# A change to a kernel

A Trainium2 kernel in raw Bass for eight cores. Each change is traced through the code before it is run; then its result is given, and at the end why.

## The inputs

From the reference program:

~~~python
D_MODEL = 1024
BATCH = 1
SEQ = 1024
DEPTH = 1
N_MIXERS = 2
N_CONV_LAYERS = (DEPTH + N_MIXERS - 1) // N_MIXERS
N_ATTN_LAYERS = DEPTH // N_MIXERS
CONV_KERNEL = 31
CONV_EXPAND = 2
HEAD_DIM = 128
HEADS_PER_GROUP = D_MODEL // HEAD_DIM
DILATED_GROUPS = ((128, 1), (512, 4), (2048, 16))
N_GROUPS = len(DILATED_GROUPS)
N_TOTAL_HEADS = N_GROUPS * HEADS_PER_GROUP
GROUP_WIDTH = HEADS_PER_GROUP * HEAD_DIM
QKV_WIDTH = N_GROUPS * 3 * GROUP_WIDTH
BLOCK = 128
ALIBI_MAX = 8.0
D_FF = 2816
FFN_KERNEL = 3
EPS = 1e-6
kernel_name = "hybrid_conformer_dilated_attn_convffn"
_drawn_inputs = setup_inputs
def setup_inputs(seed: int = 0) -> dict:
    key = jax.random.key(seed)
    ks = jax.random.split(key, 24)
    f32 = jnp.float32
    nrm = lambda k, shape, scale: jax.random.normal(k, shape, f32) * scale
    D, Lc, La = D_MODEL, N_CONV_LAYERS, N_ATTN_LAYERS
    return {
        "x": jax.random.normal(ks[0], (BATCH, SEQ, D), f32),
        "norm_mix": 1.0 + nrm(ks[1], (DEPTH, D), 0.02),
        "norm_ffn": 1.0 + nrm(ks[2], (DEPTH, D), 0.02),
        "cm_w_in": nrm(ks[3], (Lc, D, CONV_EXPAND * D), D ** -0.5),
        "cm_b_in": nrm(ks[4], (Lc, CONV_EXPAND * D), 0.02),
        "cm_dw": nrm(ks[5], (Lc, CONV_KERNEL, D), CONV_KERNEL ** -0.5),
        "cm_dw_b": nrm(ks[6], (Lc, D), 0.02),
        "cm_ln_g": 1.0 + nrm(ks[7], (Lc, D), 0.02),
        "cm_ln_b": nrm(ks[8], (Lc, D), 0.02),
        "cm_w_out": nrm(ks[9], (Lc, D, D), D ** -0.5),
        "cm_b_out": nrm(ks[10], (Lc, D), 0.02),
        "at_w_qkv": nrm(ks[11], (La, D, QKV_WIDTH), D ** -0.5),
        "at_q_norm": 1.0 + nrm(ks[12], (La, N_TOTAL_HEADS, HEAD_DIM), 0.02),
        "at_k_norm": 1.0 + nrm(ks[13], (La, N_TOTAL_HEADS, HEAD_DIM), 0.02),
        "at_w_out": nrm(ks[14], (La, GROUP_WIDTH, D), GROUP_WIDTH ** -0.5),
        "ff_w_up": nrm(ks[15], (DEPTH, D, 2 * D_FF), D ** -0.5),
        "ff_dw": nrm(ks[16], (DEPTH, FFN_KERNEL, 2 * D_FF), FFN_KERNEL ** -0.5),
        "ff_dw_b": nrm(ks[17], (DEPTH, 2 * D_FF), 0.02),
        "ff_w_down": nrm(ks[18], (DEPTH, D_FF, D), D_FF ** -0.5),
    }
def setup_inputs(seed=0):
    import zlib
    import numpy as np
    out = dict(_drawn_inputs(seed))
    spreads = {}
    factors = {'norm_mix': 4.163,
     'norm_ffn': 4.129,
     'cm_b_in': 4.276,
     'cm_ln_g': 4.179,
     'cm_ln_b': 5.058,
     'cm_b_out': 3.004,
     'ff_dw_b': 4.381,
     'cm_dw_b': 5.21}
    for name, (base, spread) in spreads.items():
        noise = np.random.default_rng([zlib.crc32(name.encode()), seed]).standard_normal(out[name].shape)
        drawn = base * np.exp(spread * noise) if base else spread * noise
        out[name] = __import__('jax').numpy.asarray(drawn.astype(out[name].dtype))
    for name, factor in factors.items():
        out[name] = (out[name] * factor).astype(out[name].dtype)
    return out
~~~

## The kernel

This version passes the check below.

~~~python
from contextlib import ExitStack
import concourse.bass as bass
from concourse import mybir
F32 = mybir.dt.float32
F32R = mybir.dt.float32r
ALU = mybir.AluOpType
ACT = mybir.ActivationFunctionType
P = 128
EPS = 1e-6
CORES = 8
PE_TILE = 6
def column_layout(KT, TAPS, NP, FFK):
    at, n = {}, 0
    for name, size in (("norm_mix", KT), ("norm_ffn", KT), ("b_in", 2 * KT), ("dw_b", KT), ("ln_g", KT), ("ln_b", KT),
                       ("b_out", KT), ("halo_mask", FFK - 1), ("dw", KT * TAPS), ("ff_dw", 2 * NP * FFK),
                       ("ff_dw_b", 2 * NP)):
        at[name] = n
        n += size
    return at, n
def conformer_ffn_core(nc, x, cols_in, w_in, w_out, w_up, w_down, out, TAPS, FFK):
    T, D = out.shape
    KT = D // P
    NP = w_up.shape[0]
    W = x.shape[2]
    TC = T + FFK - 1
    PAD = TAPS - 1
    HALO = W - T
    assert HALO == PAD + FFK - 1 and T == P and KT == 8 and w_in.shape[0] == KT
    at, NCOLS = column_layout(KT, TAPS, NP, FFK)
    EARLY = at["dw"] + TAPS
    FIRST_TAPS = (18, 19, 18, 19, 18, 19, 23, 20)
    PE_TAPS = FIRST_TAPS[PE_TILE]
    DVE_TILES = tuple(c for c in range(KT) if c != PE_TILE)
    POOL_SUMS = [0]
    for taps in FIRST_TAPS:
        POOL_SUMS.append(POOL_SUMS[-1] + TAPS - taps - 1)
    PRODUCTS_BEFORE = (0, 6, 19, 31, 44, 56, 69, 77)
    SQUARES_AFTER = (83, 89)
    GLU_AT = {0: {16: 1}, 1: {15: 2}, 2: {13: 3}, 3: {11: 4}, 4: {8: 5}, 5: {6: 6}}
    JOIN_AT, JOIN_POOL_AT = 1, 5
    RING = 6
    RMS1_AFTER = 6
    WARM_UPS, KEEP_WARM = 8, 8
    FIRST_GATE_AFTER = 5
    RESIDUALS_FIRST = 4
    SQUARES_FOLDED = {3: (1, 2, 3), 4: (4,), 5: (5,), 6: (6,)}
    SHIFT_TILES, SHIFT_AFTER = (0, 1, 2), 5
    SHIFT_PRODUCT = 66
    SHIFTED_LATE, SHIFT_AT = 5, (5, 11)
    STATS = (0, 1, 2, 3, 4, 5, 6, 7)
    BIG, SMALL = 8, 8
    CH = 1
    LAG = 2
    WD = LAG + 1
    NCH = KT // CH
    SUMMED, FOLDS = 2, 4
    HALVES = (slice(0, KT // 2), slice(KT // 2, KT))
    B_GATE, B_A, B_STAT, B_PECONV = 0, 2, 7, 0
    B_IDLE = 5
    B_CONV = (4, 5)
    B_MEAN, B_VAR, B_RMS2 = 6, 7, 4
    B_OUT = (0, 1, 2, 3, 4, 5, 4, 5)
    B_DOWN = 6
    UP_BANKS = 6
    ctx = ExitStack()
    with ctx:
        def sb(name, shape, dt=F32):
            return ctx.enter_context(nc.sbuf_tensor(name, shape, dt))
        def sem(name):
            return ctx.enter_context(nc.semaphore(name))
        xT = sb("xT", [P, KT, W])
        sq = sb("sq", [P, KT, W])
        xg = sb("xg", [P, KT, W])
        first_tile = sb("first_tile", [P, 2, W])
        hT = sb("hT", [P, KT, W])
        uT = sb("uT", [P, KT, W])
        vT = sb("vT", [P, KT, TC])
        zT = sb("zT", [P, KT, TC])
        x2T = sb("x2T", [P, KT, TC])
        std = sb("std", [P, W])
        rstd = sb("rstd", [P, W])
        sig = sb("sig", [P, 2, W])
        prods = sb("prods", [P, RING, TC])
        pool_acc = sb("pool_acc", [P, 2, TC])
        pool_sum = sb("pool_sum", [P, 2, TC])
        pe_part = sb("pe_part", [P, TC])
        neg_shift = sb("neg_shift", [P, TC])
        off_sq = sb("off_sq", [P, TC])
        var = sb("var", [P, TC])
        cols = sb("cols", [P, NCOLS])
        ones = sb("ones", [P, P])
        ident = sb("ident", [P, P])
        eps = sb("eps", [P, 1])
        unread = sb("unread", [P, 1])
        diag = sb("diag", [P, PE_TAPS, P])
        big = sb("big", [P, BIG, 2, KT, P])
        small = sb("small", [P, SMALL, D])
        wd_hi = sb("wd_hi", [P, WD, D], F32R)
        wd_lo = sb("wd_lo", [P, WD, D], F32R)
        y_g = sb("y_g", [P, 2, T])
        y_v = sb("y_v", [P, 2, T])
        silu_g = sb("silu_g", [P, 2, T])
        act = sb("act", [P, 2, T])
        act_hi = sb("act_hi", [P, LAG + 1, T], F32R)
        act_lo = sb("act_lo", [P, LAG + 1, T], F32R)
        out_sb = sb("out_sb", [P, D])
        ps = ctx.enter_context(nc.psum_tensor("ps", [P, 8, 512], F32))
        def col(name, n=0):
            o = at[name] + n
            return cols[:, o:o + 1]
        def tap_col(c, j):
            return col("dw", (0 if c == PE_TILE else c + (c < PE_TILE)) * TAPS + j)
        x_loaded = [sem(f"x_loaded{n}") for n in range(2)]
        cols_loaded, taps_loaded, stored = sem("cols_loaded"), sem("taps_loaded"), sem("stored")
        gate0_loaded = [sem(f"gate0_loaded{n}") for n in range(2)]
        big_loaded = [sem(f"big_loaded{n}") for n in range(BIG)]
        small_loaded = [sem(f"small_loaded{n}") for n in range(SMALL)]
        ones_ready, ident_zero, ident_ready, diag_ready = (
            sem("ones_ready"), sem("ident_zero"), sem("ident_ready"), sem("diag_ready"))
        x_folded, rms1_summed, std1_ready, rstd1_ready, h1_ready = (
            sem("x_folded"), sem("rms1_summed"), sem("std1_ready"), sem("rstd1_ready"), sem("h1_ready"))
        xg_ready, first_scaled = sem("xg_ready"), sem("first_scaled")
        gate_done, a_done, sig_raw, sig_ready, glu_ready = (
            sem("gate_done"), sem("a_done"), sem("sig_raw"), sem("sig_ready"), sem("glu_ready"))
        dve_tap = [sem("dve_tap_even"), sem("dve_tap_odd")]
        dve_conv, dve_joined, product_ready, pool_tap, pe_conv, pe_conv_out = (
            sem("dve_conv"), sem("dve_joined"), sem("product_ready"), sem("pool_tap"), sem("pe_conv"),
            sem("pe_conv_out"))
        shift_summed, shift_ready, shifted, part_shifted, v_squared, off_ready, squares_ready = (
            sem("shift_summed"), sem("shift_ready"), sem("shifted"), sem("part_shifted"), sem("v_squared"),
            sem("off_ready"), sem("squares_ready"))
        off_squared, centred, var_ready, std_ready, rstd_ready, scaled, z_ready = (
            sem("off_squared"), sem("centred"), sem("var_ready"), sem("std_ready"),
            sem("rstd_ready"), sem("scaled"), sem("z_ready"))
        out_done, x2_ready, x2_squared, x2_folded, rms2_summed, std2_ready, rstd2_raw, rstd2_ready, h2_ready = (
            sem("out_done"), sem("x2_ready"), sem("x2_squared"), sem("x2_folded"), sem("rms2_summed"),
            sem("std2_ready"), sem("rstd2_raw"), sem("rstd2_ready"), sem("h2_ready"))
        x2g_ready, first_up_ready = sem("x2g_ready"), sem("first_up_ready")
        up_g, up_v, g_first, v_first, g_second, v_second, g_taps, v_taps = (
            sem("up_g"), sem("up_v"), sem("g_first"), sem("v_first"), sem("g_second"), sem("v_second"),
            sem("g_taps"), sem("v_taps"))
        silu_ready, act_ready, act_hi_ready, act_lo_ready, wd_hi_ready, wd_lo_ready, down_done = (
            sem("silu_ready"), sem("act_ready"), sem("act_hi_ready"), sem("act_lo_ready"), sem("wd_hi_ready"),
            sem("wd_lo_ready"), sem("down_done"))
        summed = [sem(f"summed{n}") for n in range(2)]
        out_ready = [sem(f"out_ready{n}") for n in range(2)]
        def conv_slot(n, e):
            return ps[:, B_CONV[n % 2], e * 256:e * 256 + TC]
        shifted_ready, squared = {PE_TILE: (pe_conv_out, 1)}, {}
        for n, c in enumerate(DVE_TILES):
            shifted_ready[c] = (shifted, 1) if c < SHIFTED_LATE else (dve_conv, n + 1)
        for c in range(KT):
            squared[c] = max(c - SHIFTED_LATE + 2, 1)
        def up_tile(p, half):
            return first_tile[:, half, 0:TC] if p == 0 else ps[:, (2 * p + half) % UP_BANKS, 0:TC]
        block = ctx.enter_context(nc.Block())
        @block.sync
        def _(sp):
            def load_big(n, src):
                sp.dma_start(big[:, n % BIG].rearrange("p g k c -> p (g k c)"), src).then_inc(big_loaded[n % BIG], 16)
            def load_small(n, src):
                sp.dma_start(small[:, n % SMALL], src).then_inc(small_loaded[n % SMALL], 16)
            for n, k in enumerate(HALVES):
                sp.dma_start(xT[:, k, :], x[:, k, :]).then_inc(x_loaded[n], 16)
                sp.dma_start(big[:, 0, 0, k].rearrange("p k c -> p (k c)"),
                             w_in[0][:, n * D // 2:(n + 1) * D // 2]).then_inc(gate0_loaded[n], 16)
            sp.dma_start(big[:, 0, 1].rearrange("p k c -> p (k c)"), w_in[0][:, D:]).then_inc(big_loaded[0], 16)
            for c in range(1, KT):
                load_big(c, w_in[c])
                if c == 1:
                    sp.dma_start(cols[:, EARLY:], cols_in[:, EARLY:]).then_inc(taps_loaded, 16)
            for m in range(KT):
                load_small(m, w_out[m])
            for p in range(BIG):
                sp.wait_ge(a_done, p + 1)
                load_big(KT + p, w_up[p])
            for p in range(NP):
                if p < SMALL:
                    sp.wait_ge(out_done, p + 1)
                else:
                    sp.wait_ge(wd_lo_ready, p - SMALL + 1)
                load_small(KT + p, w_down[p])
                if p + BIG < NP:
                    sp.wait_ge(up_v, p + 1)
                    load_big(KT + BIG + p, w_up[p + BIG])
            sp.wait_ge(out_ready[0], 1)
            sp.dma_start(out[:, 0:D // 2], out_sb[:, 0:D // 2]).then_inc(stored, 16)
            sp.wait_ge(stored, 2 * 16)
        @block.gpsimd
        def _(pool):
            g = nc.gpsimd
            g.memset(ones[:, :], 1.0 / D).then_inc(ones_ready, 1)
            g.memset(eps[:, :], EPS).then_inc(ones_ready, 1)
            g.memset(ident[:, :], 0.0).then_inc(ident_zero, 1)
            pool.wait_ge(ident_zero, 1)
            g.affine_select(out=ident[:, :], in_=ident[:, :], compare_op=ALU.not_equal, fill=1.0, base=0,
                            pattern=[[-1, P]], channel_multiplier=1).then_inc(ident_ready, 1)
            pool.wait_ge(ident_ready, 1)
            pool.wait_ge(cols_loaded, 16)
            o = at["dw"]
            g.tensor_tensor(diag[:, :, :], ident[:, :].unsqueeze(1).broadcast_to([P, PE_TAPS, P]),
                            cols[:, o:o + PE_TAPS].unsqueeze(2).broadcast_to([P, PE_TAPS, P]),
                            ALU.mult).then_inc(diag_ready, 1)
            number = 0
            for c in range(KT):
                count = TAPS - FIRST_TAPS[c]
                for i in range(2, count + 1):
                    pool.wait_ge(product_ready, number + min(i + 1, count))
                    summed_so_far = POOL_SUMS[c] + (i - 2 if i == count else max(i - 3, 0))
                    if summed_so_far:
                        pool.wait_ge(pool_tap, summed_so_far)
                    acc = pool_acc[:, i % 2, :]
                    if i < count:
                        before = prods[:, (number + i - 2) % RING, :] if i < 4 else acc
                        ins = g.tensor_tensor(acc, before, prods[:, (number + i) % RING, :], ALU.add)
                    else:
                        n = DVE_TILES.index(c) if c != PE_TILE else 0
                        if n >= 2:
                            pool.wait_ge(dve_conv, n - 1)
                        dst = pe_part[:, :] if c == PE_TILE else pool_sum[:, n % 2, :]
                        ins = g.tensor_tensor(dst, pool_acc[:, 0, :], pool_acc[:, 1, :], ALU.add)
                    ins.then_inc(pool_tap, 1)
                number += count
                if c == PE_TILE:
                    pool.wait_ge(shift_ready, 1)
                    pool.wait_ge(pool_tap, POOL_SUMS[c + 1])
                    g.tensor_tensor(pe_part[:, :], pe_part[:, :], neg_shift[:, :], ALU.add).then_inc(part_shifted, 1)
            for p in range(NP):
                pool.wait_ge(wd_hi_ready, p + 1)
                g.tensor_tensor(wd_lo[:, p % WD, :], small[:, p % SMALL, :], wd_hi[:, p % WD, :].bitcast(F32),
                                ALU.subtract).then_inc(wd_lo_ready, 1)
        @block.scalar
        def _(a):
            s = nc.scalar
            a.dma_start(cols[:, 0:EARLY], cols_in[:, 0:EARLY]).then_inc(cols_loaded, 16)
            a.wait_ge(ones_ready, 2)
            def load_table(func):
                s.activation(unread[:, :], eps[:, :], func)
            load_table(ACT.Sqrt)
            a.wait_ge(x_loaded[0], 16)
            a.wait_ge(cols_loaded, 16)
            for k in range(KT):
                if k == KT // 2:
                    a.wait_ge(x_loaded[1], 16)
                s.activation(xg[:, k, :], xT[:, k, :], ACT.Copy, scale=col("norm_mix", k)).then_inc(xg_ready, 1)
            a.wait_ge(rms1_summed, 1)
            s.activation(std[:, :], ps[:, B_STAT, 0:W], ACT.Sqrt, bias=eps[:, :]).then_inc(std1_ready, 1)
            load_table(ACT.Sigmoid)
            def sigmoid(c):
                if c == 0:
                    a.wait_ge(first_scaled, 1)
                    gate = first_tile[:, 0, :]
                else:
                    a.wait_ge(gate_done, c + 1)
                    gate = ps[:, B_GATE + c % 2, 0:W]
                if c >= 2:
                    a.wait_ge(glu_ready, c - 1)
                s.activation(sig[:, c % 2, :], gate, ACT.Sigmoid,
                             bias=col("b_in", KT + c)).then_inc(sig_raw, 1)
                a.wait_ge(sig_raw, c + 1)
                s.activation(sig[:, c % 2, 0:HALO], sig[:, c % 2, 0:HALO], ACT.Copy,
                             scale=col("halo_mask")).then_inc(sig_ready, 1)
            products = [(c, i) for c in range(KT) for i in range(TAPS - FIRST_TAPS[c])]
            def product(number):
                c, i = products[number]
                j = FIRST_TAPS[c] + i
                if i == 0:
                    a.wait_ge(glu_ready, c + 1)
                if number >= RING:
                    m, k = products[number - RING]
                    a.wait_ge(pool_tap, POOL_SUMS[m] + (k - 1 if k >= 2 else k + 1))
                s.activation(prods[:, number % RING, :], uT[:, c, j:j + TC], ACT.Copy,
                             scale=tap_col(c, j)).then_inc(product_ready, 1)
            def shift():
                a.wait_ge(shift_summed, 1)
                s.activation(neg_shift[:, :], ps[:, B_MEAN, 0:TC], ACT.Copy,
                             scale=-KT / len(SHIFT_TILES)).then_inc(shift_ready, 1)
            def square(first, end):
                a.wait_ge(*shifted_ready[end - 1])
                s.activation(sq[:, first:end, 0:TC], vT[:, first:end, :], ACT.Square).then_inc(v_squared, 1)
            a.wait_ge(taps_loaded, 16)
            ends = PRODUCTS_BEFORE[1:] + (len(products),)
            for c in range(KT):
                sigmoid(c)
                for number in range(PRODUCTS_BEFORE[c], ends[c]):
                    product(number)
                    if number == SHIFT_PRODUCT:
                        shift()
                    if number == SQUARES_AFTER[0]:
                        square(0, SHIFTED_LATE)
                    if number == SQUARES_AFTER[1]:
                        square(SHIFTED_LATE, SHIFTED_LATE + 1)
            load_table(ACT.Sqrt)
            for c in range(SHIFTED_LATE + 1, KT):
                if c == PE_TILE:
                    a.wait_ge(pe_conv, 1)
                    s.activation(vT[:, c, :], ps[:, B_PECONV, 0:TC], ACT.Identity, bias=col("dw_b", c)).then_inc(pe_conv_out, 1)
                square(c, c + 1)
            a.wait_ge(off_ready, 1)
            s.activation(off_sq[:, :], ps[:, B_MEAN, 0:TC], ACT.Square).then_inc(off_squared, 1)
            a.wait_ge(var_ready, 1)
            s.activation(std[:, 0:TC], var[:, :], ACT.Sqrt, bias=eps[:, :]).then_inc(std_ready, 1)
            for k in range(KT):
                a.wait_ge(scaled, k // CH + 1)
                s.activation(zT[:, k, :], vT[:, k, :], ACT.Silu, scale=col("ln_g", k),
                             bias=col("ln_b", k)).then_inc(z_ready, 1)
            load_table(ACT.Sqrt)
            for m in range(KT):
                a.wait_ge(x2_ready, m + 1)
                s.activation(sq[:, m, 0:TC], x2T[:, m, :], ACT.Square).then_inc(x2_squared, 1)
                s.activation(xg[:, m, 0:TC], x2T[:, m, :], ACT.Copy, scale=col("norm_ffn", m)).then_inc(x2g_ready, 1)
            a.wait_ge(rms2_summed, 1)
            s.activation(std[:, 0:TC], ps[:, B_RMS2, 0:TC], ACT.Sqrt, bias=eps[:, :]).then_inc(std2_ready, 1)
            def split_down(p):
                a.wait_ge(small_loaded[p % SMALL], 16 * (p // SMALL + 2))
                if p >= WD:
                    a.wait_ge(down_done, p - WD + 1)
                s.activation(wd_hi[:, p % WD, :], small[:, p % SMALL, :], ACT.Copy).then_inc(wd_hi_ready, 1)
            for p in range(NP):
                split_down(p)
                for half, y, done, first in ((0, y_g, up_g, g_first), (1, y_v, up_v, v_first)):
                    f = p + half * NP
                    if p == 0:
                        a.wait_ge(first_up_ready, half + 1)
                    else:
                        a.wait_ge(done, p + 1)
                    if p >= 2:
                        a.wait_ge(act_ready, p - 1)
                    s.activation(y[:, p % 2, :], up_tile(p, half)[:, FFK - 1:], ACT.Identity,
                                 scale=col("ff_dw", (FFK - 1) * 2 * NP + f), bias=col("ff_dw_b", f)).then_inc(first, 1)
                a.wait_ge(g_taps, p + 1)
                s.activation(silu_g[:, p % 2, :], y_g[:, p % 2, :], ACT.Silu).then_inc(silu_ready, 1)
                a.wait_ge(act_ready, p + 1)
                if p > LAG:
                    a.wait_ge(down_done, p - LAG)
                s.activation(act_hi[:, p % (LAG + 1), :], act[:, p % 2, :], ACT.Copy).then_inc(act_hi_ready, 1)
            a.wait_ge(summed[1], 1)
            s.activation(out_sb[:, D // 2:], ps[:, B_DOWN + 1, :], ACT.Copy).then_inc(out_ready[1], 1)
            a.wait_ge(out_ready[1], 1)
            a.dma_start(out[:, D // 2:], out_sb[:, D // 2:]).then_inc(stored, 16)
        @block.vector
        def _(dve):
            v = nc.vector
            for n, k in enumerate(HALVES):
                dve.wait_ge(x_loaded[n], 16)
                v.tensor_tensor(sq[:, k, :], xT[:, k, :], xT[:, k, :], ALU.mult).then_inc(x_folded, 1)
            n, folds = KT // 2, 2
            while n >= SUMMED:
                dve.wait_ge(x_folded, folds)
                v.tensor_tensor(sq[:, 0:n, :], sq[:, 0:n, :], sq[:, n:2 * n, :], ALU.add).then_inc(x_folded, 1)
                n, folds = n // 2, folds + 1
            dve.wait_ge(std1_ready, 1)
            v.reciprocal(rstd[:, :], std[:, :]).then_inc(rstd1_ready, 1)
            dve.wait_ge(rstd1_ready, 1)
            dve.wait_ge(cols_loaded, 16)
            dve.wait_ge(x_loaded[0], 16)
            for k in range(KT):
                v.scalar_tensor_tensor(out=hT[:, k, :], in0=xT[:, k, :], scalar=col("norm_mix", k), in1=rstd[:, :],
                                       op0=ALU.mult, op1=ALU.mult).then_inc(h1_ready, 1)
                for after, half, bank, done in ((FIRST_GATE_AFTER, 0, B_GATE, gate_done), (KT - 1, 1, B_A, a_done)):
                    if k == after:
                        dve.wait_ge(done, 1)
                        v.tensor_tensor(first_tile[:, half, :], ps[:, bank, 0:W], rstd[:, :],
                                        ALU.mult).then_inc(first_scaled, 1)
            def glu(c):
                dve.wait_ge(sig_ready, c + 1)
                if c == 0:
                    dve.wait_ge(first_scaled, 2)
                    value = first_tile[:, 1, :]
                else:
                    dve.wait_ge(a_done, c + 1)
                    value = ps[:, B_A + c % 2, 0:W]
                v.scalar_tensor_tensor(out=uT[:, c, :], in0=value, scalar=col("b_in", c),
                                       in1=sig[:, c % 2, :], op0=ALU.add, op1=ALU.mult).then_inc(glu_ready, 1)
            next_glu = [0]
            def glu_up_to(c):
                while next_glu[0] <= c:
                    glu(next_glu[0])
                    next_glu[0] += 1
            def join(n, ends):
                c = DVE_TILES[n]
                for e in range(2):
                    dve.wait_ge(dve_tap[e], ends[e])
                other = conv_slot(n, FIRST_TAPS[c] % 2)
                v.tensor_tensor(vT[:, c, :], vT[:, c, :], other, ALU.add).then_inc(dve_joined, 1)
            def join_pool(n):
                c = DVE_TILES[n]
                dve.wait_ge(dve_joined, n + 1)
                dve.wait_ge(pool_tap, POOL_SUMS[c + 1])
                v.tensor_tensor(vT[:, c, :], vT[:, c, :], pool_sum[:, n % 2, :], ALU.add).then_inc(dve_conv, 1)
            dve.wait_ge(taps_loaded, 16)
            taps_done = [0, 0]
            for n, c in enumerate(DVE_TILES):
                glu_up_to(c)
                dve.wait_ge(glu_ready, c + 1)
                ends = tuple(taps_done)
                taps = FIRST_TAPS[c]
                for j in range(taps):
                    e = j % 2
                    if j >= 2:
                        dve.wait_ge(dve_tap[e], taps_done[e])
                    elif n >= 2:
                        dve.wait_ge(dve_joined, n - 1)
                    acc, src, w = conv_slot(n, e), uT[:, c, j:j + TC], tap_col(c, j)
                    if j == 0:
                        ins = v.tensor_scalar(acc, src, w, col("dw_b", c), ALU.mult, ALU.add)
                    elif j == 1 and c >= SHIFTED_LATE:
                        dve.wait_ge(shift_ready, 1)
                        ins = v.scalar_tensor_tensor(out=acc, in0=src, scalar=w, in1=neg_shift[:, :], op0=ALU.mult,
                                                     op1=ALU.add)
                    elif j == 1:
                        ins = v.tensor_scalar(acc, src, w, None, ALU.mult)
                    else:
                        dst = vT[:, c, :] if j == taps - 1 else acc
                        ins = v.scalar_tensor_tensor(out=dst, in0=src, scalar=w, in1=acc, op0=ALU.mult, op1=ALU.add)
                    ins.then_inc(dve_tap[e], 1)
                    taps_done[e] += 1
                    if n and j == JOIN_AT:
                        join(n - 1, ends)
                    if n and j == JOIN_POOL_AT:
                        join_pool(n - 1)
                    if (c, j) == SHIFT_AT:
                        dve.wait_ge(shift_ready, 1)
                        dve.wait_ge(dve_conv, n)
                        v_n = vT[:, 0:SHIFTED_LATE, :]
                        v.tensor_tensor(v_n, v_n, neg_shift[:, :].unsqueeze(1).broadcast_to([P, SHIFTED_LATE, TC]),
                                        ALU.add).then_inc(shifted, 1)
                    if j in GLU_AT.get(c, {}):
                        glu_up_to(GLU_AT[c][j])
            join(n, taps_done)
            join_pool(n)
            assert next_glu[0] == KT
            def over_tiles(ap, width=TC):
                return ap.unsqueeze(1).broadcast_to([P, CH, width])
            dve.wait_ge(squares_ready, 1)
            dve.wait_ge(off_squared, 1)
            v.tensor_tensor(var[:, :], ps[:, B_VAR, 0:TC], off_sq[:, :], ALU.subtract).then_inc(var_ready, 1)
            for n in range(NCH):
                v_n = vT[:, n * CH:(n + 1) * CH, :]
                v.tensor_tensor(v_n, v_n, over_tiles(ps[:, B_MEAN, 0:TC]), ALU.subtract).then_inc(centred, 1)
                if n == 0:
                    dve.wait_ge(std_ready, 1)
                    v.reciprocal(rstd[:, 0:TC], std[:, 0:TC]).then_inc(rstd_ready, 1)
                    dve.wait_ge(rstd_ready, 1)
                dve.wait_ge(centred, n + 1)
                v.tensor_tensor(v_n, v_n, over_tiles(rstd[:, 0:TC]), ALU.mult).then_inc(scaled, 1)
            for m in range(KT):
                dve.wait_ge(out_done, m + 1)
                v.scalar_tensor_tensor(out=x2T[:, m, :], in0=ps[:, B_OUT[m], 0:TC], scalar=col("b_out", m),
                                       in1=xT[:, m, PAD:], op0=ALU.add, op1=ALU.add).then_inc(x2_ready, 1)
                for k in SQUARES_FOLDED.get(m, ()):
                    dve.wait_ge(x2_squared, k + 1)
                    if k > 1:
                        dve.wait_ge(x2_folded, k - 1)
                    v.tensor_tensor(sq[:, 0, 0:TC], sq[:, 0, 0:TC], sq[:, k, 0:TC], ALU.add).then_inc(x2_folded, 1)
            dve.wait_ge(std2_ready, 1)
            dve.wait_ge(scaled, NCH)
            v.reciprocal(rstd[:, 0:TC], std[:, 0:TC]).then_inc(rstd2_raw, 1)
            o = at["halo_mask"]
            dve.wait_ge(rstd2_raw, 1)
            v.tensor_tensor(rstd[:, 0:FFK - 1], rstd[:, 0:FFK - 1], cols[:, o:o + FFK - 1], ALU.mult).then_inc(rstd2_ready, 1)
            dve.wait_ge(rstd2_ready, 1)
            dve.wait_ge(x2_ready, KT)
            for k in range(KT):
                v.scalar_tensor_tensor(out=hT[:, k, 0:TC], in0=x2T[:, k, :], scalar=col("norm_ffn", k),
                                       in1=rstd[:, 0:TC], op0=ALU.mult, op1=ALU.mult).then_inc(h2_ready, 1)
            for half, done in ((0, up_g), (1, up_v)):
                dve.wait_ge(done, 1)
                v.tensor_tensor(up_tile(0, half), ps[:, half, 0:TC], rstd[:, 0:TC], ALU.mult).then_inc(first_up_ready, 1)
            for p in range(NP):
                for half, y, first, second, taps in ((0, y_g, g_first, g_second, g_taps),
                                                     (1, y_v, v_first, v_second, v_taps)):
                    f, up = p + half * NP, up_tile(p, half)
                    y_p = y[:, p % 2, :]
                    dve.wait_ge(first, p + 1)
                    v.scalar_tensor_tensor(out=y_p, in0=up[:, 1:1 + T], scalar=col("ff_dw", 2 * NP + f), in1=y_p,
                                           op0=ALU.mult, op1=ALU.add).then_inc(second, 1)
                    dve.wait_ge(second, p + 1)
                    v.scalar_tensor_tensor(out=y_p, in0=up[:, 0:T], scalar=col("ff_dw", f), in1=y_p,
                                           op0=ALU.mult, op1=ALU.add).then_inc(taps, 1)
                dve.wait_ge(silu_ready, p + 1)
                dve.wait_ge(v_taps, p + 1)
                if p >= 2:
                    dve.wait_ge(act_lo_ready, p - 1)
                v.tensor_tensor(act[:, p % 2, :], silu_g[:, p % 2, :], y_v[:, p % 2, :], ALU.mult).then_inc(act_ready, 1)
                dve.wait_ge(act_hi_ready, p + 1)
                v.tensor_tensor(act_lo[:, p % (LAG + 1), :], act[:, p % 2, :], act_hi[:, p % (LAG + 1), :].bitcast(F32),
                                ALU.subtract).then_inc(act_lo_ready, 1)
            dve.wait_ge(summed[0], 1)
            v.tensor_copy(out_sb[:, 0:D // 2], ps[:, B_DOWN, :]).then_inc(out_ready[0], 1)
        @block.tensor
        def _(pe):
            mm = nc.tensor.matmul
            def keep_busy(times):
                for n in range(times):
                    mm(ps[:, B_IDLE, 0:P], ones[:, :], ones[:, :], start=True, stop=True)
            pe.wait_ge(ones_ready, 2)
            keep_busy(WARM_UPS)
            def rms1():
                pe.wait_ge(ones_ready, 2)
                pe.wait_ge(x_folded, FOLDS)
                for k in range(SUMMED):
                    ins = mm(ps[:, B_STAT, 0:W], ones[:, :], sq[:, k, :], start=(k == 0), stop=(k == SUMMED - 1))
                ins.then_inc(rms1_summed, 1)
            for c in range(KT):
                for half, bank, signal in ((0, B_GATE, gate_done), (1, B_A, a_done)):
                    if c or half:
                        pe.wait_ge(big_loaded[c], 16)
                    if c >= 2:
                        pe.wait_ge(glu_ready, c - 1)
                    for k in range(KT):
                        if c == half == 0:
                            pe.wait_ge(gate0_loaded[k * 2 // KT], 16)
                            pe.wait_ge(xg_ready, k + 1)
                        if c == 1 and half == 0:
                            pe.wait_ge(h1_ready, k + 1)
                        ins = mm(ps[:, bank + c % 2, 0:W], big[:, c % BIG, half, k, :], (hT if c else xg)[:, k, :],
                                 start=(k == 0), stop=(k == KT - 1))
                        if c == half == 0 and k == RMS1_AFTER:
                            rms1()
                    ins.then_inc(signal, 1)
                if c == SHIFT_AFTER:
                    pe.wait_ge(dve_conv, len(SHIFT_TILES))
                    for k in SHIFT_TILES:
                        ins = mm(ps[:, B_MEAN, 0:TC], ones[:, :], vT[:, k, :], start=(k == SHIFT_TILES[0]),
                                 stop=(k == SHIFT_TILES[-1]))
                    ins.then_inc(shift_summed, 1)
            def stats():
                for c in STATS:
                    start, stop = c == STATS[0], c == STATS[-1]
                    if c not in SHIFT_TILES:
                        pe.wait_ge(*shifted_ready[c])
                        off = mm(ps[:, B_MEAN, 0:TC], ones[:, :], vT[:, c, :], start=(c == off_tiles[0]), stop=stop)
                    pe.wait_ge(v_squared, squared[c])
                    squares = mm(ps[:, B_VAR, 0:TC], ones[:, :], sq[:, c, 0:TC], start=start, stop=stop)
                    if stop:
                        off.then_inc(off_ready, 1)
                        squares.then_inc(squares_ready, 1)
            off_tiles = [c for c in STATS if c not in SHIFT_TILES]
            pe.wait_ge(diag_ready, 1)
            pe.wait_ge(glu_ready, PE_TILE + 1)
            for j in range(PE_TAPS):
                mm(ps[:, B_PECONV, 0:TC], diag[:, j, :], uT[:, PE_TILE, j:j + TC], start=(j == 0), stop=False)
            pe.wait_ge(ident_ready, 1)
            pe.wait_ge(part_shifted, 1)
            mm(ps[:, B_PECONV, 0:TC], ident[:, :], pe_part[:, :], start=False, stop=True).then_inc(pe_conv, 1)
            pe.wait_ge(shift_ready, 1)
            stats()
            keep_busy(KEEP_WARM)
            def out_tile(m, k):
                ins = mm(ps[:, B_OUT[m], 0:TC], small[:, m, k * P:(k + 1) * P], zT[:, k, :],
                         start=(k == 0), stop=(k == KT - 1))
                if k == KT - 1:
                    ins.then_inc(out_done, 1)
            for m in range(KT):
                pe.wait_ge(small_loaded[m], 16)
            for k in range(KT):
                pe.wait_ge(z_ready, k + 1)
                for m in range(KT // 2):
                    out_tile(m, k)
            for m in range(KT // 2, KT):
                if m >= 6:
                    pe.wait_ge(x2_ready, m - 1)
                for k in range(KT):
                    out_tile(m, k)
            def residual(tiles):
                for k in tiles:
                    pe.wait_ge(x2_ready, k + 1)
                    n = k * P % 512
                    mm(ps[:, B_DOWN + k * P // 512, n:n + P], x2T[:, k, FFK - 1:], ident[:, :], start=(n == 0), stop=False,
                       is_transpose=True, skip_group_check=True)
            pe.wait_ge(x2_folded, KT - 2)
            mm(ps[:, B_RMS2, 0:TC], ones[:, :], sq[:, 0, 0:TC], start=True, stop=False)
            pe.wait_ge(ident_ready, 1)
            residual(range(RESIDUALS_FIRST))
            pe.wait_ge(x2_squared, KT)
            mm(ps[:, B_RMS2, 0:TC], ones[:, :], sq[:, KT - 1, 0:TC], start=False, stop=True).then_inc(rms2_summed, 1)
            residual(range(RESIDUALS_FIRST, KT))
            def up(p):
                pe.wait_ge(big_loaded[p % BIG], 16 * (p // BIG + 2))
                for half, signal, free in ((0, up_g, g_taps), (1, up_v, v_taps)):
                    if p >= UP_BANKS // 2:
                        pe.wait_ge(free, p - UP_BANKS // 2 + 1)
                    for k in range(KT):
                        h2 = hT[:, k, 0:TC]
                        if p == 0:
                            pe.wait_ge(x2g_ready, k + 1)
                            h2 = xg[:, k, 0:TC]
                        elif p == 1 and half == 0:
                            pe.wait_ge(h2_ready, k + 1)
                        ins = mm(ps[:, (2 * p + half) % UP_BANKS, 0:TC], big[:, p % BIG, half, k, :], h2,
                                 start=(k == 0), stop=(k == KT - 1))
                    ins.then_inc(signal, 1)
            def down(p, banks=(0, 1)):
                pe.wait_ge(wd_lo_ready, p + 1)
                pe.wait_ge(act_hi_ready, p + 1)
                for n in banks:
                    c = slice(n * 512, (n + 1) * 512)
                    for i, (lhs, rhs) in enumerate(((act_hi, wd_hi), (act_hi, wd_lo), (act_lo, wd_hi))):
                        if i == 2:
                            pe.wait_ge(act_lo_ready, p + 1)
                        ins = mm(ps[:, B_DOWN + n, :], lhs[:, p % (LAG + 1), :], rhs[:, p % WD, c], start=False,
                                 stop=(p == NP - 1 and i == 2), skip_group_check=True)
                    if p == NP - 1:
                        ins.then_inc(summed[n], 1)
                return ins
            for p in range(NP):
                up(p)
                if p >= LAG:
                    down(p - LAG).then_inc(down_done, 1)
            for n in range(2):
                for p in range(NP - LAG, NP):
                    down(p, (n,))
def kernel(x, norm_mix, norm_ffn, cm_w_in, cm_b_in, cm_dw, cm_dw_b, cm_ln_g, cm_ln_b, cm_w_out, cm_b_out,
           at_w_qkv, at_q_norm, at_k_norm, at_w_out, ff_w_up, ff_dw, ff_dw_b, ff_w_down):
    import numpy as np
    import concourse.bacc as bacc
    from concourse.bass_utils import run_bass_kernel_spmd
    seq, d = x.shape[1:]
    taps, ffk, ff = cm_dw.shape[1], ff_dw.shape[1], ff_w_down.shape[1]
    kt, npair, t = d // P, ff // P, seq // CORES
    halo = taps - 1 + ffk - 1
    w = t + halo
    def columns(vec):
        return np.asarray(vec).reshape(-1, P).T
    w_in = np.asarray(cm_w_in)[0].reshape(kt, P, 2, kt, P)[:, :, ::-1].transpose(3, 1, 2, 0, 4).reshape(kt, P, -1)
    w_out = np.asarray(cm_w_out)[0].reshape(kt, P, kt, P).transpose(2, 1, 0, 3).reshape(kt, P, -1)
    w_up = np.asarray(ff_w_up)[0].reshape(kt, P, 2, npair, P).transpose(3, 1, 2, 0, 4).reshape(npair, P, -1)
    w_down = np.asarray(ff_w_down)[0].reshape(npair, P, d)
    tiles = [PE_TILE] + [c for c in range(kt) if c != PE_TILE]
    dw = np.asarray(cm_dw)[0].reshape(taps, kt, P).transpose(2, 1, 0)[:, tiles].reshape(P, -1)
    shared = {k: np.ascontiguousarray(v) for k, v in
              (("w_in", w_in), ("w_out", w_out), ("w_up", w_up), ("w_down", w_down))}
    x_padded = np.concatenate([np.zeros((halo, d), np.float32), np.asarray(x)[0]], axis=0)
    in_maps = []
    for core in range(CORES):
        mask = np.full((P, ffk - 1), 0.0 if core == 0 else 1.0, np.float32)
        table = np.concatenate(
            [columns(norm_mix), columns(norm_ffn), columns(cm_b_in), columns(cm_dw_b), columns(cm_ln_g),
             columns(cm_ln_b), columns(cm_b_out), mask, dw, columns(ff_dw), columns(ff_dw_b)], axis=1)
        x_core = x_padded[core * t:core * t + w].reshape(w, kt, P).transpose(2, 1, 0)
        arrays = {"x": np.ascontiguousarray(x_core), "cols": np.ascontiguousarray(table), **shared}
        in_maps.append({f"in_{k}": v for k, v in arrays.items()})
    nc = bacc.Bacc("TRN2", target_bir_lowering=False)
    aps = {k: nc.dram_tensor(f"in_{k}", v.shape, F32, kind="ExternalInput").ap() for k, v in arrays.items()}
    out = nc.dram_tensor("out", (t, d), F32, kind="ExternalOutput").ap()
    conformer_ffn_core(nc, aps["x"], aps["cols"], aps["w_in"], aps["w_out"], aps["w_up"], aps["w_down"], out,
                       taps, ffk)
    r = run_bass_kernel_spmd(nc, in_maps, core_ids=list(range(CORES)))
    return np.concatenate([r.results[core]["out"] for core in range(CORES)], axis=0).reshape(x.shape)
~~~

## The check

Each version is built for the chip and then run in the instruction-level simulator with its race detector on. The run must end, and the outputs must be finite and agree with the reference within bounds. A version can fail by a data race, a semaphore race, a deadlock, NaN or inf, wrong values, a read of memory that it has not written, or a refusal by the build. The simulator fills memory that was never written with NaN and refuses most reads of bytes that still belong to an earlier tile. The race detector takes semaphore waits and drains, with what follows from them, as order. Queue order serves between TensorE's matmuls and transposes, except in the row-tile case below; on another engine it does not order a compute instruction's write after an earlier compute instruction's read, whatever the distance. It also counts as data races, when nothing orders them, two engines on one PSUM bank and 32-partition quadrant, reads included; two matmuls from different row tiles of one tiling mode into one bank and quadrant; and two Pool instructions in which different Q7 cores both read or both write the same 16 partitions, the cores being counted from each operand's start partition. A wait on an engine's compute instruction covers its earlier compute instructions. Most reads of SBUF or PSUM bytes last written under another tensor's name are refused, padding included.

## Change 1, to the kernel above

~~~diff
--- before.py
+++ after.py
@@ -41,6 +41,7 @@
     RING = 6
     RMS1_AFTER = 6
     WARM_UPS, KEEP_WARM = 8, 8
+    PACED_IN, PACE_COLS = 3, 96
     FIRST_GATE_AFTER = 5
     RESIDUALS_FIRST = 4
     SQUARES_FOLDED = {3: (1, 2, 3), 4: (4,), 5: (5,), 6: (6,)}
@@ -57,6 +58,7 @@
     HALVES = (slice(0, KT // 2), slice(KT // 2, KT))
     B_GATE, B_A, B_STAT, B_PECONV = 0, 2, 7, 0
     B_IDLE = 5
+    B_PACE, PACE_AT = 6, 256
     B_CONV = (4, 5)
     B_MEAN, B_VAR, B_RMS2 = 6, 7, 4
     B_OUT = (0, 1, 2, 3, 4, 5, 4, 5)
@@ -90,6 +92,7 @@
         cols = sb("cols", [P, NCOLS])
         ones = sb("ones", [P, P])
         ident = sb("ident", [P, P])
+        zeros = sb("zeros", [P, P])
         eps = sb("eps", [P, 1])
         unread = sb("unread", [P, 1])
         diag = sb("diag", [P, PE_TAPS, P])
@@ -115,6 +118,7 @@
         gate0_loaded = [sem(f"gate0_loaded{n}") for n in range(2)]
         big_loaded = [sem(f"big_loaded{n}") for n in range(BIG)]
         small_loaded = [sem(f"small_loaded{n}") for n in range(SMALL)]
+        zeros_ready = sem("zeros_ready")
         ones_ready, ident_zero, ident_ready, diag_ready = (
             sem("ones_ready"), sem("ident_zero"), sem("ident_ready"), sem("diag_ready"))
         x_folded, rms1_summed, std1_ready, rstd1_ready, h1_ready = (
@@ -192,6 +196,7 @@
             g.memset(ones[:, :], 1.0 / D).then_inc(ones_ready, 1)
             g.memset(eps[:, :], EPS).then_inc(ones_ready, 1)
             g.memset(ident[:, :], 0.0).then_inc(ident_zero, 1)
+            g.memset(zeros[:, :], 0.0).then_inc(zeros_ready, 1)
             pool.wait_ge(ident_zero, 1)
             g.affine_select(out=ident[:, :], in_=ident[:, :], compare_op=ALU.not_equal, fill=1.0, base=0,
                             pattern=[[-1, P]], channel_multiplier=1).then_inc(ident_ready, 1)
@@ -494,8 +499,13 @@
             def keep_busy(times):
                 for n in range(times):
                     mm(ps[:, B_IDLE, 0:P], ones[:, :], ones[:, :], start=True, stop=True)
+            def rest(times):
+                for n in range(times):
+                    mm(ps[:, B_PACE, PACE_AT:PACE_AT + PACE_COLS], zeros[:, :], zeros[:, 0:PACE_COLS], start=True,
+                       stop=True)
             pe.wait_ge(ones_ready, 2)
             keep_busy(WARM_UPS)
+            pe.wait_ge(zeros_ready, 1)
             def rms1():
                 pe.wait_ge(ones_ready, 2)
                 pe.wait_ge(x_folded, FOLDS)
@@ -518,6 +528,8 @@
                                  start=(k == 0), stop=(k == KT - 1))
                         if c == half == 0 and k == RMS1_AFTER:
                             rms1()
+                        if (c or half) and c < PACED_IN and k % 4 == 3:
+                            rest(1)
                     ins.then_inc(signal, 1)
                 if c == SHIFT_AFTER:
                     pe.wait_ge(dve_conv, len(SHIFT_TILES))
@@ -558,11 +570,14 @@
                 pe.wait_ge(z_ready, k + 1)
                 for m in range(KT // 2):
                     out_tile(m, k)
+                rest(1)
             for m in range(KT // 2, KT):
                 if m >= 6:
                     pe.wait_ge(x2_ready, m - 1)
                 for k in range(KT):
                     out_tile(m, k)
+                    if k % 4 == 3:
+                        rest(1)
             def residual(tiles):
                 for k in tiles:
                     pe.wait_ge(x2_ready, k + 1)
~~~

### Trace

1. The hunks in diff order.
   - Constants `PACED_IN, PACE_COLS = 3, 96`.
   - `B_PACE, PACE_AT = 6, 256`, which names PSUM bank 6, columns 256 to 351.
   - SBUF tensor `zeros`, [128, 128] fp32, 512 bytes per partition.
   - Semaphore `zeros_ready`.
   - A Pool memset of `zeros` that increments `zeros_ready`.
   - Helper `rest` on TensorE, plus `pe.wait_ge(zeros_ready, 1)` after the warm-up.
   - `rest(1)` in the input projection for tiles 0 (second half), 1 and 2, at k = 3 and 7.
   - `rest(1)` after each k of the first out-projection loop (m = 0..3), and at k = 3 and 7 of each later tile m = 4..7.

2. Space for `zeros`. With W = 160 and TC = 130, the five [8, W] tensors take 25600 bytes and the three [8, TC] tensors 12480. `big` takes 65536, `small` 32768, the `wd` pair 24576 and `diag` 11776. The remaining tensors bring the old total to 198112, so the new one is 198624. The SBUF page of the Trainium skill gives about 208 KiB usable, which is 212992. It fits, with about 14 KB over.

3. Is `zeros` written before it is read? `g.memset(zeros[:, :], 0.0).then_inc(zeros_ready, 1)` is the only writer, and its range is the full tensor. `pe.wait_ge(zeros_ready, 1)` comes before the input projection, so it precedes every `rest`. `zeros_ready` has one increment and one waiter at value 1, so there is no semaphore ambiguity. The memset waits on nothing, so the new wait cannot deadlock. Its Pool neighbours write `ident`, other bytes, and the affine select still has its `ident_zero` wait.

4. Operand legality of `rest`. The stationary operand is `zeros` [128, 128] and the moving operand [128, 96], both fp32 in SBUF. The output is [128, 96] fp32 in bank 6, bytes 1024 to 1407 of 2048, inside one bank. Nothing here gives the build a reason to refuse.

5. Input-projection trips.
   - c = 0, half 1: `rest` at k = 3 while the group in bank 2 (`B_A`) is open, and at k = 7 after its `stop`.
   - c = 1: both halves at k = 3 and 7, groups in banks 1 and 3.
   - c = 2: groups in banks 0 and 2.
   - c = 3: `c < PACED_IN` is false.

   Does `start=True` in bank 6 hurt an open group? The zero region is the output's own bank and the quadrants written, so banks 0 to 3 keep their bits.

   Does another engine use bank 6 this early? `B_MEAN` is first written by TensorE at `c == SHIFT_AFTER`, that is c = 5, and ScalarE's `shift()` reads it only after `shift_summed`. At that point `start=(k == SHIFT_TILES[0])` clears the bits again. DVE's convolution slots are in banks 4 and 5, and `B_STAT` is bank 7. The early rests touch a bank nobody else is using.

6. Before the out-projection, TensorE finishes `stats()`, whose mean group in `B_MEAN` closes with `stop` at tile 7 and signals `off_ready`. `keep_busy(KEEP_WARM)` writes bank 5. Then comes the loop `pe.wait_ge(z_ready, k + 1)`, four `out_tile` calls to banks 0..3, then `rest(1)` to bank 6. The question is who still reads bank 6 at that time.

7. DVE readers of bank 6: `v.tensor_tensor(v_n, v_n, over_tiles(ps[:, B_MEAN, 0:TC]), ALU.subtract).then_inc(centred, 1)`, once for each n = 0..7, since CH = 1 and NCH = 8. Each subtraction reads bank 6, columns 0 to 129, on all four quadrants. The per-n order on DVE is subtract n, wait `centred`, multiply n with `scaled`, then subtract n + 1.

8. Trip k = 0. TensorE waits `z_ready >= 1`. ScalarE gives that after `a.wait_ge(scaled, 1)` and one Silu. `scaled` = 1 comes from DVE's multiply for n = 0, so TensorE is ordered after subtract 0 only. DVE goes on to subtract 1 without waiting on TensorE. Its only waits in this loop are `std_ready`, `rstd_ready` and `centred`, none of which comes from TensorE. So `rest` of k = 0 writes bank 6 with no order against subtracts 1 to 7.

9. Middle trip k = 3: `z_ready >= 4` covers `scaled` 4 and thus subtracts 0 to 3. Subtracts 4 to 7 remain unordered. Trip k = 6 covers subtracts 0 to 6, leaving subtract 7. Trip k = 7 waits `z_ready >= 8`, which covers all eight subtracts, so that one is ordered.

10. Do the disjoint columns save it? The write is at columns 256 to 351 and the reads at 0 to 129. The PSUM page of the Trainium skill says that a TensorE write and a VectorE read on one bank and quadrant collide even at disjoint columns, and that ordering has to be by bank and quadrant. The check counts the same thing as a data race. The column offset therefore does not help. No later wait orders the pair either: DVE first waits on TensorE again at `out_done`, after the subtracts, and that orders nothing the other way for `rest` at k = 0.

11. ScalarE's reads of bank 6. `off_sq` is read from `B_MEAN` before `off_squared`, which DVE waits for before `var`, which leads on to `std`, `rstd`, `scaled` and `z_ready`. That read is ordered before the first out-phase `rest`. The early `shift()` read lies before `stats()` through `shift_ready`.

12. Remaining places. Rests for m = 4..7 follow `z_ready` 8, so all subtracts are done. Residual transposes start bank 6 anew with `start=(n == 0)` at k = 0, and later columns 256 and up are overwritten by the transposes of k = 2 and 3 because their bits were cleared. No zeros leak into the sum, so values would be right. No wait was removed and no cycle is added.

13. Weighing. The unordered TensorE writes at k = 0..6 against DVE's mean subtractions in bank 6 are missing an order on every schedule. The mean columns themselves are not overwritten, and no other fault was found in space, operands, semaphores or values. The forecast is a data race by PSUM bank conflict between `rest(1)` in the first out-projection loop and the centring subtract of the next tile.

Verdict before the run: it fails with a data race (chance of passing: 3 in 100).

### Result

The version failed with a data race.

~~~text
PsumBankConflict: PSUM bank conflict (core 0): PE WRITE(ps) and the earlier DVE READ(ps) both use PSUM bank 6, partitions 0-31, and nothing orders them: the earlier instruction is DVE instruction #176 and engine PE is only synchronized with DVE instructions through #173.
Prior Instruction I-1471 : DVE TensorTensor out=[dt.float32@vT_set+260:[[1040, 128], [1, 130]]] in=[dt.float32@vT_set+260:[[1040, 128], [1, 130]], dt.float32@ps_set+3072:[[4096, 128], [1, 130]]] op=AluOpType.subtract  update:S[centred]++1
Current Instruction I-2134 :  PE Matmult out=[dt.float32@ps_set+3328:[[4096, 128], [1, 96]]] in=[dt.float32@zeros_set:[[128, 128], [1, 96]], dt.float32@zeros_set:[[128, 128], [1, 128]]] start_tensor_calc=True stop_tensor_calc=True tile_size=(128, 128) tile_position=(0, 0) 
~~~

## Trying a fix

Steps 8 to 10 found it: I-2134 writes `ps_set+3328`, bank 6 column 256, for k = 0. I-1471 is subtract 2, at `vT_set+260`, DVE #176; `scaled` = 1 covers only #173, multiply 0. These rests need an unread bank; `B_IDLE` already is one there.

~~~diff
--- before.py
+++ after.py
@@ -500,7 +500,7 @@
                 for n in range(times):
                     mm(ps[:, B_IDLE, 0:P], ones[:, :], ones[:, :], start=True, stop=True)
-            def rest(times):
+            def rest(times, bank=B_PACE):
                 for n in range(times):
-                    mm(ps[:, B_PACE, PACE_AT:PACE_AT + PACE_COLS], zeros[:, :], zeros[:, 0:PACE_COLS], start=True,
+                    mm(ps[:, bank, PACE_AT:PACE_AT + PACE_COLS], zeros[:, :], zeros[:, 0:PACE_COLS], start=True,
                        stop=True)
             pe.wait_ge(ones_ready, 2)
@@ -571,5 +571,5 @@
                 for m in range(KT // 2):
                     out_tile(m, k)
-                rest(1)
+                rest(1, B_IDLE)
             for m in range(KT // 2, KT):
                 if m >= 6:
~~~

`stats()` waits for `dve_conv` 7, so every convolution read of bank 5 precedes these rests, and `keep_busy(KEEP_WARM)` already writes there. Output groups 0 to 3 lie in banks 0 to 3; tile 5 starts bank 5 only afterwards. The later bank 6 rests follow `z_ready` 8, hence all subtracts, and the input rests precede its first user. No count or space changes. The remaining risk is a second conflict hidden by the first, which looks small. Chance of passing: 95 in 100.

The patched version passed the check.

The run confirms that moving the seven unordered rests, with the k = 7 one, to `B_IDLE` clears the race and hides no second fault; the patched version was not run on a chip. The patch cures the fault. It adds no wait and keeps every `rest`, so it gives up only the single pacing bank. Bank 7 (`B_VAR`) would serve too by the code: its last DVE read comes before any `scaled`. That was not run.

## Why change 1 failed

The rule is in the check's text and on the PSUM page of the Trainium skill: accesses by two engines are kept apart by bank and 32-partition quadrant, not by column.

Before the change, the next TensorE write to bank 6 after the centring was `residual`, behind `x2_folded` and `x2_ready`, which DVE signals after all its subtracts.

A chip would be harmed when the two overlap: that page gives `PSUM_COLLISION`, status 1004, and wrong data for the reader (not run).

The trace in hindsight. Steps 7 to 10 decided it: `z_ready >= 1` orders only subtract 0, and separate columns do not help.

One detail differs from the message. Step 13 has "the centring subtract of the next tile". The message reports tile 2, while the tile after the k = 0 trip is tile 1. The subtract of tile 1 is unordered too, but it is not the pair reported; step 8's range 1 to 7 contains both.

The trace named no second fault, and the pass of the patched version agrees. The check also accepted its values, with the out-projection rests of m = 4..7 still in bank 6 as step 12 describes; the first loop's rests had by then left that bank.

To carry over. When a filler matmul is added in a PSUM bank, list every read and write by another engine of any column of that bank in the quadrants that the matmul writes, and check that waits order each of them before or after the matmul, not just the first.
